# A change to a kernel

A Trainium2 kernel in raw Bass. Each change is traced through the code before it is run; then its result is given, and at the end why.

## The inputs

From the reference program:

~~~python
D_MODEL = 1024
BATCH = 1
SEQ = 256
DEPTH = 2
CHUNK = 64
CONV_K = 4
EPS = 1e-6
H_A = 4
DK_A = 128
DV_A = 128
H_B = 4
DK_B = 64
DV_B = 128
H_C = 4
DK_C = 64
DV_C = 128
GLA_RANK = 16
GLA_TAU = 16.0
QK_A = H_A * DK_A
V_A = H_A * DV_A
QK_B = H_B * DK_B
V_B = H_B * DV_B
QK_C = H_C * DK_C
V_C = H_C * DV_C
N_BRANCH = 3
BRANCH_WIDTH = V_A
IN_SPLITS = (QK_A, QK_A, V_A, V_A, H_A, H_A,
             QK_B, QK_B, V_B, V_B, H_B, H_B,
             QK_C, QK_C, V_C, V_C, GLA_RANK)
IN_WIDTH = sum(IN_SPLITS)
D_FF = 2816
N_EXPERTS = 8
TOP_K = 2
D_FF_EXPERT = 3584
N_DENSE = (DEPTH + 1) // 2
N_MOE = DEPTH // 2
kernel_name = "hybrid_deltanet_mlstm_gla_moe_adaln"
~~~

The reference program's inputs, by name, type and shape:

~~~text
x: float32 [1, 256, 1024]
c: float32 [1, 1024]
w_ada: float32 [2, 1024, 6144]
b_ada: float32 [2, 6144]
g_mix: float32 [2, 1024]
g_ffn: float32 [2, 1024]
g_final: float32 [1024]
w_in: float32 [2, 1024, 5152]
conv_a: float32 [2, 4, 1536]
a_log: float32 [2, 4]
dt_bias: float32 [2, 4]
norm_a: float32 [2, 128]
conv_b: float32 [2, 4, 512]
b_i: float32 [2, 4]
b_f: float32 [2, 4]
norm_b: float32 [2, 128]
w_gla2: float32 [2, 16, 256]
b_gla: float32 [2, 256]
norm_c: float32 [2, 128]
w_br: float32 [2, 3, 512, 1024]
w_mg: float32 [2, 3, 1024, 1024]
b_mg: float32 [2, 3, 1024]
w_o: float32 [2, 1024, 1024]
w1_d: float32 [1, 1024, 2816]
w3_d: float32 [1, 1024, 2816]
w2_d: float32 [1, 2816, 1024]
w_router: float32 [1, 1024, 8]
b_router: float32 [1, 8]
w1_e: float32 [1, 8, 1024, 3584]
w3_e: float32 [1, 8, 1024, 3584]
w2_e: float32 [1, 8, 3584, 1024]
~~~

## The kernel

This version passes the check below. Parts that the changes do not touch are left out, as marked.

~~~python
from contextlib import ExitStack
import numpy as np
import concourse.bass as bass
from concourse import mybir
F32 = mybir.dt.float32
U32 = mybir.dt.uint32
ACT = mybir.ActivationFunctionType
ALU = mybir.AluOpType
X = mybir.AxisListType.X
P = 128
D = 1024
KD = D // P
SEQ = 256
NT = SEQ // P
L = 64
NCH = SEQ // L
H = 4
DEPTH = 2
W512 = 512
NEG = -1.0e30
EPS = 1e-6
D_FF = 2816
N_EXP = 8
D_FFE = 3584
RING = 7
NBANK = 4
# ... lines 27 to 43 left out
        for hf in range(2):
            plan += [("mg", l, g, k, hf) for k in range(2)] + [("br", l, g, hf)]
    for hf in range(2):
        plan += [("wo", l, k, hf) for k in range(2)]
    return plan
def ffn_widths(dff):
    return [W512] * (dff // W512) + ([dff % W512] if dff % W512 else [])
def job_plan(l):
# ... lines 52 to 79 left out
        for hf in range(2):
            j += [(n, l, g, hf, t) for t in range(NT) for n in ("mg", "br")]
    j += [("mT", l, t, q) for t in range(NT) for q in range(2)]
# ... lines 83 to 99 stand in the diff
    with ExitStack() as ctx:
        sems = {}
        def S(name):
            if name not in sems:
                sems[name] = ctx.enter_context(nc.semaphore(name))
            return sems[name]
        def sb(name, shape, dt=F32):
            return ctx.enter_context(nc.sbuf_tensor(name, shape, dt))
        ring = sb("ring", [P, RING, 4, W512])
        xs = sb("xs", [P, NT, D])
        mod = sb("mod", [P, 4, D])
        hT = sb("hT", [P, KD, SEQ])
# ... lines 112 to 119 left out
        ones = sb("ones", [P, P])
# ... lines 121 to 134 left out
        st = sb("st", [P, 64])
        comb = sb("comb", [P, NT, 8])
        scal = sb("scal", [P, 12, NT, 16])
        WORK = 25650
        work = sb("work", [P, WORK])
        used = [0]
# ... lines 141 to 158 left out
        lt_at = used[0]
        LT = wk(NT * 512, NT, 512)
        AT = wk(NT * 512, NT, 512)
        WB = wk(NT * 512, NT, 512)
# ... lines 163 to 168 stand in the diff
        vb = wk(NT * 512, NT, 512)
        uu_at = used[0]
# ... lines 171 to 175 left out
        kw = wk(NT * 256, NT, 256)
        keC = wk(NT * 256, NT, 256)
        qg = wk(2 * SEQ, 2, SEQ)
        keT = wk(2 * SEQ, 2, SEQ)
# ... lines 180 to 185 left out
        grow = zA.rearrange("p t n -> p (t n)")
# ... lines 187 to 190 left out
        mg_s = [XB[:, 0, :], XB[:, 1, :]]
        merged = work[:, 12 * SEQ:12 * SEQ + NT * D].rearrange("p (t d) -> p t d", t=NT)
        mT = work[:, uu_at:uu_at + NT * D].rearrange("p (k i) -> p k i", i=SEQ)
# ... lines 194 to 200 stand in the diff
            return scal[:, kind, :, a:a + n]
        def at(where, t=None, n=4):
# ... lines 203 to 212 left out
        spB = sb("spB", [P, NCH, 4])
# ... lines 214 to 219 stand in the diff
        order = []
        for l in range(DEPTH):
            order += job_plan(l)
# ... lines 223 to 245 stand in the diff
            sp.dma_start(xs[:], x[0].rearrange("(t p) d -> p t d", p=P)).then_inc(S("x_landed"), 16)
            n = 0
            def slab(src, width=W512, kt=4):
                nonlocal n
                if n >= RING:
                    sp.wait_ge(S("slab_used"), n - RING + 1)
                sp.dma_start(ring[:, n % RING, 0:kt, 0:width],
                             src.rearrange("(k p) n -> p k n", p=P)).then_inc(S(f"slab{n % RING}"), 16)
# ... lines 254 to 259 stand in the diff
                        slab(rows4(w_ada[l], key[2], key[3]))
                    elif key[0] == "in":
                        slab(rows4(w_in[l], key[2], key[3]))
# ... lines 263 to 268 left out
                if l == 0:
                    for f, wd in enumerate(ffn_widths(D_FF)):
# ... lines 271 to 294 stand in the diff
        @block.gpsimd
        def _(pool):
# ... lines 297 to 300 left out
            def chain(ins):
                k[0] += 1
                ins.then_inc(S("pool_chain"), 1)
                pool.wait_ge(S("pool_chain"), k[0])
            chain(pool.memset(ident[:], 0.0))
            chain(pool.affine_select(out=ident[:], in_=ident[:], compare_op=ALU.not_equal, fill=1.0, base=0,
                                     pattern=[[-1, P]], channel_multiplier=1))
# ... lines 308 to 310 left out
            chain(pool.affine_select(out=sv, in_=sv, compare_op=ALU.is_ge, fill=0.0, base=0,
                                     pattern=[[-L, 2], [0, L]], channel_multiplier=1))
# ... lines 313 to 326 left out
            chain(pool.affine_select(out=half[:], in_=half[:], compare_op=ALU.is_ge, fill=0.0, base=L - 1,
                                     pattern=[[L, 2], [0, P]], channel_multiplier=-1))
            chain(pool.memset(lev_m[:], 0.0))
            for lev in range(6):
# ... lines 331 to 334 left out
                chain(pool.affine_select(out=v, in_=v, compare_op=ALU.is_ge, fill=0.0, base=0,
                                         pattern=[[-2 * b, q], [0, b]], channel_multiplier=1))
                chain(pool.affine_select(out=v, in_=v, compare_op=ALU.is_ge, fill=0.0, base=b - 1,
                                         pattern=[[2 * b, q], [0, b]], channel_multiplier=-1))
# ... lines 339 to 345 left out
            chain(pool.memset(cf16[:], -1.0))
# ... lines 347 to 352 stand in the diff
                    pool.wait_ge(S("x_ready"), 2 * NT)
                def small(dst, src):
                    pool.dma_start(dst, src).then_inc(S("small_landed"), 16)
# ... lines 356 to 377 left out
                pool.wait_ge(S("h_ready"), (2 * l + 1) * NT)
# ... lines 379 to 382 left out
                pool.dma_start(grow, g_ffn[l:l + 1, :].broadcast_to([P, D])).then_inc(S("gffn_landed"), 16)
                pool.wait_ge(S("y_branch"), l * 6 + 4)
# ... lines 385 to 391 stand in the diff
        def _(pe):
            nj = [0]
            ns = [0]
            lows = [0]
            def begin(key):
                i = nj[0]
                assert order[i] == key, (order[i], key)
                if i >= NBANK:
                    pe.wait_ge(S(f"bank_free{i % NBANK}"), i // NBANK)
                return banks[i % NBANK]
            def end(ins):
                nj[0] += 1
                ins.then_inc(S("mm_done"), 1)
            def slab_at(i):
                pe.wait_ge(S(f"slab{i % RING}"), 16 * (i // RING + 1))
                return ring[:, i % RING]
            def take():
                ns[0] += 1
                return slab_at(ns[0] - 1)
            def mm(o, a, b, start, stop, **kw):
                return pe.matmul(o, a, b, start=start, stop=stop, skip_group_check=True, **kw)
            def T(o, a):
                n = a.shape[0]
                return pe.transpose(o, a, ident[0:n, 0:n])
# ... lines 416 to 422 left out
            def over_d(o, act_t, slabs, wd=W512):
                for k in range(KD):
                    ins = mm(o[:, 0:wd], act_t[:, k, :], slabs[k // 4][:, k % 4, 0:wd], k == 0, k == KD - 1)
                return ins
# ... lines 427 to 436 left out
            pending = []
            def release(n):
                pending.append((nj[0], n))
# ... lines 440 to 445 stand in the diff
            def transposes(key, src_of, n=4):
                o = begin(key)
# ... lines 448 to 452 left out
            pe.transpose(banks[7][:, 0:8], crow[:], ident[0:8, 0:8]).then_inc(S("c_turned"), 1)
            pe.wait_ge(S("cact_ready"), 1)
            for l in range(DEPTH):
# ... lines 456 to 646 left out
                for hf in range(2):
# ... lines 648 to 651 left out
                    release(2)
                flush()
# ... lines 654 to 783 stand in the diff
            def chain(ins):
                k[0] += 1
                ins.then_inc(S("act_chain"), 1)
                act.wait_ge(S("act_chain"), k[0])
            def job(key):
                act.wait_ge(S("mm_done"), JOB[key] + 1)
                return banks[JOB[key] % NBANK]
            def free(key, ins):
                ins.then_inc(S(f"bank_free{JOB[key] % NBANK}"), 1)
            def done(name, ins, n=1):
                ins.then_inc(S(name), n)
# ... lines 795 to 808 left out
            for l in range(DEPTH):
# ... lines 810 to 823 left out
                            act.sem_inc(S(f"bank_free{JOB[('hT', l, which, t, q)] % NBANK}"), 1)
# ... lines 825 to 828 left out
                act.sem_inc(S(f"bank_free{JOB[('gT', l)] % NBANK}"), 1)
# ... lines 830 to 933 left out
                for g in range(3):
                    for hf in range(2):
                        for t in range(NT):
# ... lines 937 to 941 left out
                            act.sem_inc(S(f"bank_free{JOB[key] % NBANK}"), 1)
                            act.sem_inc(S("mgate_ready"), 1)
                            m += 1
                for t in range(NT):
                    for q in range(2):
# ... lines 947 to 949 left out
                        act.sem_inc(S(f"bank_free{JOB[key] % NBANK}"), 1)
                        act.sem_inc(S("mT_ready"), 1)
                act.wait_ge(S("x_ready"), (2 * l + 1) * NT)
                rms(l, 1)
# ... lines 954 to 1005 stand in the diff
        def _(v):
            k = [0]
            def chain(ins):
                k[0] += 1
                ins.then_inc(S("dve_chain"), 1)
                v.wait_ge(S("dve_chain"), k[0])
            def job(key):
                v.wait_ge(S("mm_done"), JOB[key] + 1)
                return banks[JOB[key] % NBANK]
            def fr(key):
                v.sem_inc(S(f"bank_free{JOB[key] % NBANK}"), 1)
# ... lines 1017 to 1025 left out
                    v.sem_inc(S("h_ready"), 1)
# ... lines 1027 to 1034 left out
            for l in range(DEPTH):
# ... lines 1036 to 1330 left out
                if l == 0:
                    widths = ffn_widths(D_FF)
                    for f, wd in enumerate(widths):
                        for t in range(NT):
                            key = ("ffn", l, "w3", f, t)
                            b = job(key)
                            v.wait_ge(S("silu_ready"), f * NT + t + 1)
                            if f > 0:
                                v.wait_ge(S("gT_ready"), (f - 1) * NT + t + 1)
                            chain(tt(fg[t][:, 0:wd], fs[t][:, 0:wd], b[:, 0:wd]))
                            fr(key)
                            v.sem_inc(S("g_ready"), 1)
                    v.wait_ge(S("down_done"), NT * len(widths))
                    for t in range(NT):
                        for hf in range(2):
                            residual(facc_ps[2 * t + hf][:], 3, t, hf, Dm[:, 0, :])
# ... lines 1347 to 1362 stand in the diff
                        other = rep(lg[:, t, :], 8)
                        chain(tt(cmp, other, mine, ALU.is_gt))
                        chain(tt(eq, other, mine, ALU.is_equal))
                        chain(tt(eq, eq, lower))
                        chain(tt(cmp, cmp, eq, ALU.add))
                        chain(v.tensor_reduce(sel[:, t, :], cmp, X, ALU.add))
# ... lines 1369 to 1374 stand in the diff
                        chain(tt(comb[:, t, :], comb[:, t, :], sel[:, t, :]))
                        chain(v.tensor_reduce(top[:, t:t + 1], comb[:, t, :], X, ALU.add))
# ... lines 1377 to 1411 stand in the diff
                v.sem_inc(S("x_ready"), 1)
# ... lines 1413 to 1419 stand in the diff
        "w1_d", "w3_d", "w2_d", "w_router", "b_router", "w1_e", "w3_e", "w2_e"]
def kernel(**inputs):
# ... lines 1422 to 1427 left out
    for name in _INS:
        a = _np.ascontiguousarray(inputs[name])
        arrays[f"in_{name}_dram"] = a
        args.append(nc.dram_tensor(f"in_{name}_dram", a.shape, _mybir.dt.from_np(a.dtype), kind="ExternalInput").ap())
    args.append(nc.dram_tensor("out_0_dram", (1, SEQ, D), F32, kind="ExternalOutput").ap())
# ... lines 1433 to 1435 left out
~~~

## The check

Each version is built for the chip and then run in the instruction-level simulator with its race detector on. The run must end, and the outputs must be finite and agree with the reference within bounds. A version can fail by a data race, a semaphore race, a deadlock, NaN or inf, wrong values, a read of memory that it has not written, or a refusal by the build. The simulator fills memory that was never written with NaN and refuses most reads of bytes that still belong to an earlier tile.

## Change 1, to the kernel above

~~~diff
--- before.py
+++ after.py
@@ -83,17 +83,34 @@
     j += [("wo", l, hf, t) for hf in range(2) for t in range(NT)]
     j += [("hT", l, 1, t, q) for t in range(NT) for q in range(2)]
     if l % 2 == 1:
-        j += [("router", l)]
+        j += [("router", l), ("rank", l)]
     return j
 def ffn_jobs(widths):
-    j, last = [], None
-    for f in range(len(widths)):
-        for t in range(NT):
-            j += [("w1", f, t), ("w3", f, t)]
-            if last is not None:
-                j += [("gT", *last)]
-            last = (f, t)
-    return j + [("gT", *last)]
+    j = []
+    for f in range(len(widths) + 1):
+        if f < len(widths):
+            j += [("w1", f, t) for t in range(NT)]
+        if f > 0:
+            j += [("gT", f - 1, t) for t in range(NT)]
+        if f < len(widths):
+            j += [("w3", f, t) for t in range(NT)]
+    return j
+NF = D_FFE // W512
+CAP = P
+BLOCKS = SEQ // CAP
+EXPERT_JOBS = [("xg", 0), ("xg", 1)] + [("sc", t, hf) for t in range(NT) for hf in range(2)] + [("pwt",)]
+for _f in range(NF + 1):
+    if _f < NF:
+        EXPERT_JOBS.append(("w1", _f))
+    if _f > 0:
+        EXPERT_JOBS.append(("gT", _f - 1))
+    if _f < NF:
+        EXPERT_JOBS.append(("w3", _f))
+MJOB = {k: i for i, k in enumerate(EXPERT_JOBS)}
+JPER = len(EXPERT_JOBS)
+JBLOCK = N_EXP * JPER + 2 * NT
+SPER = 6 * NF
+MRING = 14
 def hybrid_kernel(nc, x, c, w_ada, b_ada, g_mix, g_ffn, g_final, w_in, conv_a, a_log, dt_bias, norm_a,
                   conv_b, b_i, b_f, norm_b, w_gla2, b_gla, norm_c, w_br, w_mg, b_mg, w_o,
                   w1_d, w3_d, w2_d, w_router, b_router, w1_e, w3_e, w2_e, out):
@@ -163,6 +180,7 @@
         AC = wk(NT * 512, NT, 512)
         Dm = wk(NT * 512, NT, 512)
         DT = wk(NT * 512, NT, 512)
+        lb_at = used[0]
         LB = wk(NT * 512, NT, 512)
         XB = wk(NT * 512, NT, 512)
         ktok = wk(NT * 512, NT, 512)
@@ -194,7 +212,17 @@
         fs = [ktok[:, i, :] for i in range(2)]
         fg = [vb[:, i, :] for i in range(2)]
         fgT = [LB[:, i, :].rearrange("p (f i) -> p f i", f=4) for i in range(2)]
-        facc = work[:, lt_at:lt_at + NT * D].rearrange("p (t d) -> p t d", t=NT)
+        h_words = NT * D
+        extra = work[:, h_words:h_words + (MRING - RING) * 2048].rearrange("p (s k n) -> p s k n", s=MRING - RING, k=4)
+        assert h_words + (MRING - RING) * 2048 <= lb_at
+        facc = work[:, uu_at:uu_at + NT * D].rearrange("p (t d) -> p t d", t=NT)
+        y = XB.rearrange("p t n -> p (t n)")
+        xgT = hT.rearrange("p k i -> p (k i)")[:, 0:D].rearrange("p (k i) -> p k i", i=P)
+        pick = kw[:, 0, :].rearrange("p (t c) -> p t c", t=NT)
+        pickw = kw[:, 1, :].rearrange("p (t c) -> p t c", t=NT)
+        pwT = keC[:, 0, :]
+        slot_no = [keT[:, 0, 0:P], keT[:, 0, P:2 * P]]
+        route = XB.rearrange("p t n -> p (t n)")
         RAW, AB_, EX, LG, SP, CUM, TOT = 0, 1, 2, 3, 4, 5, 6
         Z1, Z2, BJ, ZE, AJ = (7, 0), (7, 4), (7, 8), (7, 12), (8, 0)
         def sc(kind, a=0, n=16):
@@ -214,6 +242,10 @@
         spc = sb("spc", [P, NCH, 2])
         aeC = sb("aeC", [P, 2, NCH])
         dB = sb("dB", [P, NT, 4])
+        sel = sb("sel", [P, NT, 8])
+        rank = sb("rank", [P, NT, 8])
+        before = sb("before", [P, P])
+        over = sb("over", [P, 1], mybir.dt.int32)
         ssA = sb("ssA", [P, NT, 8])
         banks = [ctx.enter_context(nc.psum_tensor(f"bank{i}", [P, 512], F32)) for i in range(8)]
         facc_ps = banks[4:8]
@@ -223,23 +255,19 @@
             if l == 0:
                 order += [("ffn", l) + k for k in ffn_jobs(ffn_widths(D_FF))]
         JOB = {k: i for i, k in enumerate(order)}
-        moe_jobs = ffn_jobs(ffn_widths(D_FFE))
-        while len(moe_jobs) % NBANK:
-            moe_jobs.append(("pad",))
-        MJOB = {k: i for i, k in enumerate(moe_jobs)}
         MOE_BASE = len(order)
         while MOE_BASE % NBANK:
             MOE_BASE += 1
         PAD0 = MOE_BASE - len(order)
-        def rows(n, o=1):
-            return n
+        assert JPER % NBANK == 0 and JBLOCK % NBANK == 0 and SPER % MRING == 0
         def bc3(ap, n):
             return ap.rearrange("p (a o) -> p a o", o=1).broadcast_to([ap.shape[0], ap.shape[1], n])
         def rep(ap, n):
             return ap.rearrange("p (o w) -> p o w", o=1).broadcast_to([ap.shape[0], n, ap.shape[1]])
         def h4(ap, w=128):
             return ap.rearrange("p (h d) -> p h d", d=w)
-        ld = {}
+        def mslot(i):
+            return ring[:, i] if i < RING else extra[:, i - RING]
         block = ctx.enter_context(nc.Block())
         @block.sync
         def _(sp):
@@ -254,6 +282,10 @@
                 n += 1
             def rows4(w, k, col, width=W512):
                 return w[k * 512:(k + 1) * 512, col:col + width]
+            def down_slabs(f):
+                wd = ffn_widths(D_FF)[f]
+                for hf in range(2):
+                    slab(w2_d[0, f * W512:f * W512 + wd, hf * W512:(hf + 1) * W512], kt=wd // P)
             for l in range(DEPTH):
                 for key in slab_plan(l):
                     if key[0] == "ada":
@@ -271,24 +303,33 @@
                         for w in (w1_d, w3_d):
                             for k in range(2):
                                 slab(rows4(w[0], k, f * W512, wd), wd)
-                        for hf in range(2):
-                            slab(w2_d[0, f * W512:f * W512 + wd, hf * W512:(hf + 1) * W512], kt=wd // P)
-            base = n
-            per = 6 * (D_FFE // W512)
-            assert per % RING == 0
-            with sp.Fori(0, N_EXP) as e:
-                m = 0
-                for f in range(D_FFE // W512):
-                    srcs = [w[0, bass.ds(e, 1), k * 512:(k + 1) * 512, f * W512:(f + 1) * W512]
-                            for w in (w1_e, w3_e) for k in range(2)]
-                    srcs += [w2_e[0, bass.ds(e, 1), f * W512:(f + 1) * W512, hf * W512:(hf + 1) * W512]
-                             for hf in range(2)]
-                    for src in srcs:
-                        slot = (base + m) % RING
-                        sp.wait_ge(S("slab_used"), e * per + (base + m - RING + 1))
-                        sp.dma_start(ring[:, slot, :, :],
-                                     src.rearrange("o (k p) n -> p (o k) n", p=P)).then_inc(S(f"slab{slot}"), 16)
-                        m += 1
+                        if f:
+                            down_slabs(f - 1)
+                    down_slabs(f)
+            total = n
+            def experts(blk):
+                with sp.Fori(0, N_EXP) as e:
+                    m = [0]
+                    def mslab(w, r0, c0):
+                        i = m[0]
+                        m[0] += 1
+                        sp.wait_ge(S("mslab_used"), e * SPER + (blk * N_EXP * SPER + i + 1))
+                        src = w[0, bass.ds(e, 1), r0:r0 + 512, c0:c0 + W512].rearrange("o (k p) n -> p (o k) n", p=P)
+                        sp.dma_start(mslot(i % MRING), src).then_inc(S(f"mslab{i % MRING}"), 16)
+                    for f in range(NF + 1):
+                        if f < NF:
+                            for w in (w1_e, w3_e):
+                                for k in range(2):
+                                    mslab(w, k * 512, f * W512)
+                        if f > 0:
+                            for hf in range(2):
+                                mslab(w2_e, (f - 1) * W512, hf * W512)
+            sp.wait_ge(S("slab_used"), total)
+            sp.wait_ge(S("h_ready"), 2 * DEPTH * NT)
+            experts(0)
+            sp.wait_ge(S("route_ready"), 1)
+            with sp.If(sp.value_load(over[0:1, 0:1], min_val=0, max_val=1) > 0):
+                experts(1)
             sp.wait_ge(S("y_ready"), 2)
             sp.dma_start(out[0].rearrange("(t p) d -> p t d", p=P), xs[:]).then_inc(S("out_stored"), 16)
             sp.wait_ge(S("out_stored"), 16)
@@ -347,6 +388,9 @@
             chain(pool.memset(bias16[:], 0.0))
             chain(pool.memset(mB[:], 0.0))
             chain(pool.memset(st[:], 0.0))
+            chain(pool.memset(before[:], 1.0))
+            chain(pool.affine_select(out=before[:], in_=before[:], compare_op=ALU.is_ge, fill=0.0, base=-1,
+                                     pattern=[[1, P]], channel_multiplier=-1))
             pool.memset(cst[:, 4:8], 0.0).then_inc(S("consts_ready"), 1)
             for l in range(DEPTH):
                 if l:
@@ -385,7 +429,10 @@
                 for g in range(3):
                     pool.dma_start(bmg[32 * g:32 * g + 1, :], b_mg[l, g:g + 1, :]).then_inc(S("bmg_landed"), 16)
             pool.wait_ge(S("h_ready"), 2 * DEPTH * NT)
-            pool.dma_start(grow, g_final.rearrange("(o d) -> o d", o=1).broadcast_to([P, D])) \
+            for b in range(BLOCKS):
+                pool.iota(slot_no[b], pattern=[[1, P]], base=b * CAP, channel_multiplier=0,
+                          allow_small_or_imprecise_dtypes=True).then_inc(S("slots_ready"), 1)
+            pool.dma_start(mod[:, 0, :], g_final.rearrange("(o d) -> o d", o=1).broadcast_to([P, D])) \
                 .then_inc(S("gfinal_landed"), 16)
         SMALLS = 21 * 16
         @block.tensor
@@ -440,6 +487,8 @@
                 if len(pending) > 1:
                     flush()
             def flush():
+                if not pending:
+                    return
                 upto, n = pending.pop(0)
                 pe.wait_ge(S("mm_done"), upto)
                 pe.sem_inc(S("slab_used"), n)
@@ -654,130 +703,142 @@
                 make_hT(1)
                 if l == 0:
                     widths = ffn_widths(D_FF)
-                    last = None
-                    def turn(f, t):
-                        pe.wait_ge(S("g_ready"), f * NT + t + 1)
-                        o = begin(("ffn", l, "gT", f, t))
-                        for i in range(widths[f] // P):
-                            ins = T(o[:, i * P:(i + 1) * P], fg[t][:, i * P:(i + 1) * P])
-                        end(ins)
-                    def down(f, t):
-                        if t == 0:
-                            slabs[f] = [slab_at(slabs[f]), slab_at(slabs[f] + 1)]
-                        s = slabs[f]
-                        pe.wait_ge(S("gT_ready"), f * NT + t + 1)
+                    def up(name, f):
+                        u = [take(), take()]
+                        for t in range(NT):
+                            o = begin(("ffn", l, name, f, t))
+                            end(over_d(o, hT[:, :, t * P:(t + 1) * P], u, widths[f]))
+                        release(2)
+                    def turn(f):
+                        for t in range(NT):
+                            pe.wait_ge(S("g_ready"), f * NT + t + 1)
+                            o = begin(("ffn", l, "gT", f, t))
+                            for i in range(widths[f] // P):
+                                ins = T(o[:, i * P:(i + 1) * P], fg[t][:, i * P:(i + 1) * P])
+                            end(ins)
+                    def down(f):
+                        s = [take(), take()]
                         kt = widths[f] // P
-                        for hf in range(2):
-                            for k in range(kt):
-                                ins = mm(facc_ps[2 * t + hf][:], fgT[t][:, k, :], s[hf][:, k, :], f == 0 and k == 0,
-                                         f == len(widths) - 1 and k == kt - 1)
-                        ins.then_inc(S("down_done"), 1)
-                    slabs = {}
-                    steps = [(f, t) for f in range(len(widths)) for t in range(NT)]
-                    for i, (f, t) in enumerate(steps):
-                        if t == 0:
-                            u = [take() for _ in range(4)]
-                            slabs[f] = ns[0]
-                            ns[0] += 2
-                        for j, name in enumerate(("w1", "w3")):
-                            o = begin(("ffn", l, name, f, t))
-                            end(over_d(o, hT[:, :, t * P:(t + 1) * P], u[2 * j:2 * j + 2], widths[f]))
-                        upto = nj[0]
-                        if t == 1 and f >= 1:
-                            pe.wait_ge(S("down_done"), 2 * f)
-                            pe.sem_inc(S("slab_used"), 2)
-                        if i > 0:
-                            turn(*steps[i - 1])
-                            down(*steps[i - 1])
-                        if t == 1:
-                            pe.wait_ge(S("mm_done"), upto)
-                            pe.sem_inc(S("slab_used"), 4)
-                    turn(*steps[-1])
-                    down(*steps[-1])
-                    pe.wait_ge(S("down_done"), 2 * len(widths))
-                    pe.sem_inc(S("slab_used"), 2)
+                        for t in range(NT):
+                            pe.wait_ge(S("gT_ready"), f * NT + t + 1)
+                            for hf in range(2):
+                                for k in range(kt):
+                                    ins = mm(facc_ps[2 * t + hf][:], fgT[t][:, k, :], s[hf][:, k, :],
+                                             f == 0 and k == 0, f == len(widths) - 1 and k == kt - 1)
+                            ins.then_inc(S("down_done"), 1)
+                        flush()
+                        pe.wait_ge(S("down_done"), NT * (f + 1))
+                        pe.sem_inc(S("slab_used"), 2)
+                    for f in range(len(widths) + 1):
+                        if f < len(widths):
+                            up("w1", f)
+                        if f > 0:
+                            turn(f - 1)
+                        if f < len(widths):
+                            up("w3", f)
+                        if f > 0:
+                            down(f - 1)
                 else:
                     o = begin(("router", l))
                     for t in range(NT):
                         for k in range(KD):
                             ins = mm(o[:, 8 * t:8 * t + 8], hT[:, k, t * P:(t + 1) * P], wrt[:, k, :], k == 0, k == KD - 1)
                     end(ins)
+                    pe.wait_ge(S("sel_ready"), 1)
+                    o = begin(("rank", l))
+                    mm(o[:, 0:8], before[:], sel[:, 0, :], True, True)
+                    mm(o[:, 8:16], before[:], sel[:, 1, :], True, False)
+                    mm(o[:, 8:16], ones[:], sel[:, 0, :], False, True)
+                    mm(o[:, 16:24], ones[:], sel[:, 0, :], True, False)
+                    end(mm(o[:, 16:24], ones[:], sel[:, 1, :], False, True))
             for i in range(PAD0):
                 pe.wait_ge(S(f"bank_free{nj[0] % NBANK}"), nj[0] // NBANK)
                 pe.wait_ge(S("mm_done"), nj[0])
                 pe.sem_inc(S("mm_done"), 1)
                 nj[0] += 1
             assert nj[0] == MOE_BASE
-            NF = D_FFE // W512
-            per, base, jper = 6 * NF, ns[0], len(moe_jobs)
-            pe.sem_inc(S("edown_done"), NT)
-            with pe.Fori(0, N_EXP) as e:
-                cnt = [0]
-                def mbegin(key):
-                    i = MJOB[key]
-                    assert i == cnt[0]
-                    pe.wait_ge(S(f"bank_free{i % NBANK}"), e * (jper // NBANK) + (MOE_BASE + i) // NBANK)
+            flush()
+            pe.sem_inc(S("mslab_used"), MRING)
+            def expert_block(blk):
+                jb = MOE_BASE + blk * JBLOCK
+                def mbegin(e, i):
+                    pe.wait_ge(S(f"bank_free{i % NBANK}"), e * (JPER // NBANK) + (jb + i) // NBANK)
                     return banks[i % NBANK]
-                def mend(ins):
-                    cnt[0] += 1
+                def scatter(e, i0):
+                    pe.wait_ge(S("ey_ready"), e + (blk * (N_EXP + 1) + 1))
+                    for t in range(NT):
+                        for hf in range(2):
+                            o = mbegin(e, i0 + 2 * t + hf)
+                            mm(o[:], pwT[:, t * P:(t + 1) * P], y[:, hf * W512:(hf + 1) * W512], True, True) \
+                                .then_inc(S("mm_done"), 1)
+                with pe.Fori(0, N_EXP) as e:
+                    got, rel = [0], []
+                    def mtake():
+                        i = got[0]
+                        got[0] += 1
+                        pe.wait_ge(S(f"mslab{i % MRING}"), e * (16 * SPER // MRING)
+                                   + (blk * N_EXP * 16 * SPER // MRING + 16 * (i // MRING + 1)))
+                        return mslot(i % MRING)
+                    def mfree():
+                        if rel:
+                            pe.wait_ge(*rel.pop(0))
+                            pe.sem_inc(S("mslab_used"), 2)
+                    def mup(name, f):
+                        u = [mtake(), mtake()]
+                        i = MJOB[(name, f)]
+                        o = mbegin(e, i)
+                        over_d(o, xgT, u).then_inc(S("mm_done"), 1)
+                        mfree()
+                        rel.append((S("mm_done"), e * JPER + (jb + i + 1)))
+                    def mturn(f):
+                        pe.wait_ge(S("eg_ready"), e * NF + (blk * N_EXP * NF + f + 3))
+                        o = mbegin(e, MJOB[("gT", f)])
+                        for i in range(4):
+                            ins = T(o[:, i * P:(i + 1) * P], fg[f % 2][:, i * P:(i + 1) * P])
+                        ins.then_inc(S("mm_done"), 1)
+                    def mdown(f):
+                        s = [mtake(), mtake()]
+                        pe.wait_ge(S("egT_ready"), e * NF + (blk * N_EXP * NF + f + 3))
+                        if f == 0:
+                            pe.wait_ge(S("ybank_free"), e + (blk * N_EXP + 1))
+                        for hf in range(2):
+                            for k in range(4):
+                                ins = mm(facc_ps[hf][:], fgT[f % 2][:, k, :], s[hf][:, k, :], f == 0 and k == 0,
+                                         f == NF - 1 and k == 3)
+                        ins.then_inc(S("edown_done"), 1)
+                        mfree()
+                        rel.append((S("edown_done"), e * NF + (blk * N_EXP * NF + f + 3)))
+                    pe.wait_ge(S("pick_ready"), e + (blk * N_EXP + 1))
+                    for q in range(2):
+                        o = mbegin(e, MJOB[("xg", q)])
+                        for k in range(4):
+                            for t in range(NT):
+                                ins = mm(o[:, k * P:(k + 1) * P], h[:, t, (4 * q + k) * P:(4 * q + k + 1) * P],
+                                         pick[:, t, :], t == 0, t == NT - 1)
+                        ins.then_inc(S("mm_done"), 1)
+                    scatter(e, MJOB[("sc", 0, 0)])
+                    o = mbegin(e, MJOB[("pwt",)])
+                    for t in range(NT):
+                        ins = T(o[:, t * P:(t + 1) * P], pickw[:, t, :])
                     ins.then_inc(S("mm_done"), 1)
-                got = [0]
-                def mtake():
-                    got[0] += 1
-                    return mslab(got[0] - 1)
-                def mslab(i):
-                    i += base
-                    pe.wait_ge(S(f"slab{i % RING}"), e * (16 * per // RING) + 16 * (i // RING + 1))
-                    return ring[:, i % RING]
-                def mturn(f, t):
-                    pe.wait_ge(S("eg_ready"), e * (NT * NF) + (NT + f * NT + t + 1))
-                    o = mbegin(("gT", f, t))
-                    for i in range(4):
-                        ins = T(o[:, i * P:(i + 1) * P], fg[t][:, i * P:(i + 1) * P])
-                    mend(ins)
-                def mdown(f, t):
-                    if t == 0:
-                        slabs[f] = [mslab(slabs[f]), mslab(slabs[f] + 1)]
-                    s = slabs[f]
-                    pe.wait_ge(S("egT_ready"), e * (NT * NF) + (NT + f * NT + t + 1))
-                    if f == 0:
-                        pe.wait_ge(S("facc_free"), e * NT + t + 1)
-                    for hf in range(2):
-                        for k in range(4):
-                            ins = mm(facc_ps[2 * t + hf][:], fgT[t][:, k, :], s[hf][:, k, :], f == 0 and k == 0,
-                                     f == NF - 1 and k == 3)
-                    ins.then_inc(S("edown_done"), 1)
-                steps = [(f, t) for f in range(NF) for t in range(NT)]
-                slabs = {}
-                for i, (f, t) in enumerate(steps):
-                    if t == 0:
-                        u = [mtake() for _ in range(4)]
-                        slabs[f] = got[0]
-                        got[0] += 2
-                    for j, name in enumerate(("w1", "w3")):
-                        o = mbegin((name, f, t))
-                        mend(over_d(o, hT[:, :, t * P:(t + 1) * P], u[2 * j:2 * j + 2]))
-                    upto = cnt[0]
-                    if t == 1 and f >= 1:
-                        pe.wait_ge(S("edown_done"), e * (NT * NF) + (NT + 2 * f))
-                        pe.sem_inc(S("slab_used"), 2)
-                    if i > 0:
-                        pf, pt = steps[i - 1]
-                        mturn(pf, pt)
-                        mdown(pf, pt)
-                    if t == 1:
-                        pe.wait_ge(S("mm_done"), e * jper + (MOE_BASE + upto))
-                        pe.sem_inc(S("slab_used"), 4)
-                pf, pt = steps[-1]
-                mturn(pf, pt)
-                mdown(pf, pt)
-                pe.wait_ge(S("edown_done"), e * (NT * NF) + (NT + 2 * (pf + 1)))
-                pe.sem_inc(S("slab_used"), 2)
-                while cnt[0] < jper:
-                    pe.wait_ge(S(f"bank_free{cnt[0] % NBANK}"), e * (jper // NBANK) + (MOE_BASE + cnt[0]) // NBANK)
-                    pe.wait_ge(S("mm_done"), e * jper + (MOE_BASE + cnt[0]))
-                    pe.sem_inc(S("mm_done"), 1)
-                    cnt[0] += 1
+                    pe.wait_ge(S("xgT_ready"), e * 2 + (blk * N_EXP * 2 + 2))
+                    for f in range(NF + 1):
+                        if f < NF:
+                            mup("w1", f)
+                        if f > 0:
+                            mturn(f - 1)
+                        if f < NF:
+                            mup("w3", f)
+                        if f > 0:
+                            mdown(f - 1)
+                    mfree()
+                pe.wait_ge(S("pwT_ready"), blk * (N_EXP + 1) + N_EXP + 1)
+                scatter(N_EXP, 0)
+            pe.sem_inc(S("edown_done"), 2)
+            expert_block(0)
+            pe.wait_ge(S("route_ready"), 1)
+            with pe.If(pe.value_load(over[0:1, 0:1], min_val=0, max_val=1) > 0):
+                expert_block(1)
         @block.scalar
         def _(act):
             k = [0]
@@ -954,52 +1015,80 @@
                 copy_hT(1)
                 if l == 0:
                     widths = ffn_widths(D_FF)
-                    steps = [(f, t) for f in range(len(widths)) for t in range(NT)]
-                    def gT_copy(f, t):
-                        key = ("ffn", l, "gT", f, t)
-                        b = job(key)
+                    def gT_copy(f):
+                        for t in range(NT):
+                            key = ("ffn", l, "gT", f, t)
+                            b = job(key)
+                            if f > 0:
+                                act.wait_ge(S("down_done"), (f - 1) * NT + t + 1)
+                            kt = widths[f] // P
+                            chain(act.activation(fgT[t][:, 0:kt, :],
+                                                 b[:, 0:widths[f]].rearrange("p (a b) -> p a b", b=P), ACT.Copy))
+                            act.sem_inc(S(f"bank_free{JOB[key] % NBANK}"), 1)
+                            act.sem_inc(S("gT_ready"), 1)
+                    for f in range(len(widths) + 1):
+                        if f < len(widths):
+                            for t in range(NT):
+                                key = ("ffn", l, "w1", f, t)
+                                b = job(key)
+                                if f > 0:
+                                    act.wait_ge(S("g_ready"), (f - 1) * NT + t + 1)
+                                done("silu_ready", act.activation(fs[t][:, 0:widths[f]], b[:, 0:widths[f]], ACT.Silu))
+                                act.wait_ge(S("silu_ready"), f * NT + t + 1)
+                                act.sem_inc(S(f"bank_free{JOB[key] % NBANK}"), 1)
                         if f > 0:
-                            act.wait_ge(S("down_done"), f * NT + t - 1)
-                        kt = widths[f] // P
-                        chain(act.activation(fgT[t][:, 0:kt, :], b[:, 0:widths[f]].rearrange("p (a b) -> p a b", b=P),
-                                             ACT.Copy))
-                        act.sem_inc(S(f"bank_free{JOB[key] % NBANK}"), 1)
-                        act.sem_inc(S("gT_ready"), 1)
-                    for i, (f, t) in enumerate(steps):
-                        b = job(("ffn", l, "w1", f, t))
-                        if f > 0:
-                            act.wait_ge(S("g_ready"), (f - 1) * NT + t + 1)
-                        done("silu_ready", act.activation(fs[t][:, 0:widths[f]], b[:, 0:widths[f]], ACT.Silu))
-                        act.wait_ge(S("silu_ready"), f * NT + t + 1)
-                        act.sem_inc(S(f"bank_free{JOB[('ffn', l, 'w1', f, t)] % NBANK}"), 1)
-                        if i > 0:
-                            gT_copy(*steps[i - 1])
-                    gT_copy(*steps[-1])
+                            gT_copy(f - 1)
             act.wait_ge(S("route_in"), 1)
             done("route_exp", act.activation(comb[:], comb[:], ACT.Exp))
-            NF = D_FFE // W512
-            jper = len(moe_jobs)
-            act.sem_inc(S("egT_ready"), NT)
-            with act.Fori(0, N_EXP) as e:
-                def mjob(key):
-                    act.wait_ge(S("mm_done"), e * jper + (MOE_BASE + MJOB[key] + 1))
-                    return banks[MJOB[key] % NBANK]
-                def mcopy(f, t):
-                    b = mjob(("gT", f, t))
-                    act.wait_ge(S("edown_done"), e * (NT * NF) + (f * NT + t + 1))
-                    act.activation(fgT[t], h4(b[:]), ACT.Copy).then_inc(S("egT_ready"), 1)
-                    act.wait_ge(S("egT_ready"), e * (NT * NF) + (NT + f * NT + t + 1))
-                    act.sem_inc(S(f"bank_free{MJOB[('gT', f, t)] % NBANK}"), 1)
-                steps = [(f, t) for f in range(NF) for t in range(NT)]
-                for i, (f, t) in enumerate(steps):
-                    b = mjob(("w1", f, t))
-                    act.wait_ge(S("eg_ready"), e * (NT * NF) + (f * NT + t + 1))
-                    act.activation(fs[t], b[:], ACT.Silu).then_inc(S("esilu_ready"), 1)
-                    act.wait_ge(S("esilu_ready"), e * (NT * NF) + (f * NT + t + 1))
-                    act.sem_inc(S(f"bank_free{MJOB[('w1', f, t)] % NBANK}"), 1)
-                    if i > 0:
-                        mcopy(*steps[i - 1])
-                mcopy(*steps[-1])
+            act.sem_inc(S("egT_ready"), 2)
+            def expert_block(blk):
+                jb = MOE_BASE + blk * JBLOCK
+                fb = blk * N_EXP * NF
+                with act.Fori(0, N_EXP) as e:
+                    def mjob(i):
+                        act.wait_ge(S("mm_done"), e * JPER + (jb + i + 1))
+                        return banks[i % NBANK]
+                    def mfree(i):
+                        act.sem_inc(S(f"bank_free{i % NBANK}"), 1)
+                    for q in range(2):
+                        i = MJOB[("xg", q)]
+                        b = mjob(i)
+                        act.activation(xgT[:, 4 * q:4 * q + 4, :], h4(b[:]), ACT.Copy).then_inc(S("xgT_ready"), 1)
+                        act.wait_ge(S("xgT_ready"), e * 2 + (blk * N_EXP * 2 + q + 1))
+                        mfree(i)
+                    i = MJOB[("pwt",)]
+                    b = mjob(i)
+                    act.activation(pwT, b[:, 0:SEQ], ACT.Copy).then_inc(S("pwT_ready"), 1)
+                    act.wait_ge(S("pwT_ready"), e + (blk * (N_EXP + 1) + 2))
+                    mfree(i)
+                    for f in range(NF + 1):
+                        if f < NF:
+                            i = MJOB[("w1", f)]
+                            b = mjob(i)
+                            act.wait_ge(S("eg_ready"), e * NF + (fb + f + 1))
+                            act.activation(fs[f % 2], b[:], ACT.Silu).then_inc(S("esilu_ready"), 1)
+                            act.wait_ge(S("esilu_ready"), e * NF + (fb + f + 1))
+                            mfree(i)
+                        if f > 0:
+                            i = MJOB[("gT", f - 1)]
+                            b = mjob(i)
+                            act.wait_ge(S("edown_done"), e * NF + (fb + f))
+                            act.activation(fgT[(f - 1) % 2], h4(b[:]), ACT.Copy).then_inc(S("egT_ready"), 1)
+                            act.wait_ge(S("egT_ready"), e * NF + (fb + f + 2))
+                            mfree(i)
+                    act.wait_ge(S("edown_done"), e * NF + (fb + NF + 2))
+                    for hf in range(2):
+                        act.activation(y[:, hf * W512:(hf + 1) * W512], facc_ps[hf][:], ACT.Copy) \
+                            .then_inc(S("ey_half"), 1)
+                    act.wait_ge(S("ey_half"), e * 2 + (blk * N_EXP * 2 + 2))
+                    act.sem_inc(S("ybank_free"), 1)
+                    act.sem_inc(S("ey_ready"), 1)
+            act.sem_inc(S("ybank_free"), 1)
+            act.wait_ge(S("route_ready"), 1)
+            expert_block(0)
+            with act.If(act.value_load(over[0:1, 0:1], min_val=0, max_val=1) > 0):
+                act.wait_ge(S("y_zero"), 2)
+                expert_block(1)
             act.wait_ge(S("x_ready"), 2 * NT * DEPTH)
             rms(DEPTH, 0)
         @block.vector
@@ -1347,16 +1436,15 @@
                         v.sem_inc(S("x_ready"), 1)
                 else:
                     b = job(("router", l))
-                    lg = LT[:, 0, 0:16].rearrange("p (t n) -> p t n", n=8)
+                    lg = route[:, 0:16].rearrange("p (t n) -> p t n", n=8)
                     chain(tt(lg, b[:, 0:16].rearrange("p (t n) -> p t n", n=8), rep(brt[:], NT), ALU.add))
                     fr(("router", l))
-                    cmp = LT[:, 0, 64:128].rearrange("p (a b) -> p a b", b=8)
-                    eq = LT[:, 0, 128:192].rearrange("p (a b) -> p a b", b=8)
-                    lower = LT[:, 0, 192:256].rearrange("p (a b) -> p a b", b=8)
+                    cmp = route[:, 64:128].rearrange("p (a b) -> p a b", b=8)
+                    eq = route[:, 128:192].rearrange("p (a b) -> p a b", b=8)
+                    lower = route[:, 192:256].rearrange("p (a b) -> p a b", b=8)
                     chain(v.memset(lower, 0.0))
                     for i in range(1, 8):
                         chain(v.memset(lower[:, i, 0:i], 1.0))
-                    sel = LT[:, 0, 256:272].rearrange("p (t n) -> p t n", n=8)
                     top = st[:, 32:34]
                     for t in range(NT):
                         mine = bc3(lg[:, t, :], 8)
@@ -1369,6 +1457,7 @@
                         chain(v.tensor_scalar(sel[:, t, :], sel[:, t, :], 2.0, None, ALU.is_lt))
                         chain(v.tensor_reduce(top[:, t:t + 1], lg[:, t, :], X, ALU.max))
                         chain(v.tensor_scalar(comb[:, t, :], lg[:, t, :], top[:, t:t + 1], None, ALU.subtract))
+                    v.sem_inc(S("sel_ready"), 1)
                     v.sem_inc(S("route_in"), 1)
                     v.wait_ge(S("route_exp"), 1)
                     for t in range(NT):
@@ -1377,35 +1466,57 @@
                         chain(v.reciprocal(top[:, t:t + 1], top[:, t:t + 1]))
                         chain(v.tensor_scalar(comb[:, t, :], comb[:, t, :], top[:, t:t + 1], None, ALU.mult))
                     chain(v.memset(facc, 0.0))
-            NF = D_FFE // W512
-            jper = len(moe_jobs)
-            v.sem_inc(S("facc_free"), NT)
+                    b = job(("rank", l))
+                    chain(v.tensor_copy(rank[:], b[:, 0:16].rearrange("p (t n) -> p t n", n=8)))
+                    chain(v.tensor_reduce(top[:, 0:1], b[:, 16:24], X, ALU.max))
+                    fr(("rank", l))
+                    chain(v.tensor_scalar(over[:], top[:, 0:1], float(CAP), None, ALU.is_gt))
             for i in range(len(order), MOE_BASE):
                 v.wait_ge(S("mm_done"), i + 1)
                 v.sem_inc(S(f"bank_free{i % NBANK}"), 1)
-            v.sem_inc(S("eg_ready"), NT)
-            with v.Fori(0, N_EXP) as e:
-                for f in range(NF):
-                    for t in range(NT):
-                        i = MJOB[("w3", f, t)]
-                        v.wait_ge(S("mm_done"), e * jper + (MOE_BASE + i + 1))
-                        v.wait_ge(S("esilu_ready"), e * (NT * NF) + (f * NT + t + 1))
-                        v.wait_ge(S("egT_ready"), e * (NT * NF) + (f * NT + t + 1))
-                        v.tensor_tensor(fg[t], fs[t], banks[i % NBANK][:], ALU.mult).then_inc(S("eg_ready"), 1)
-                        v.wait_ge(S("eg_ready"), e * (NT * NF) + (NT + f * NT + t + 1))
+            v.wait_ge(S("slots_ready"), BLOCKS)
+            def expert_block(blk):
+                jb = MOE_BASE + blk * JBLOCK
+                fb = blk * N_EXP * NF
+                def add_scattered(e, i0):
+                    for t in range(NT):
+                        for hf in range(2):
+                            i = i0 + 2 * t + hf
+                            v.wait_ge(S("mm_done"), e * JPER + (jb + i + 1))
+                            dst = facc[:, t, hf * W512:(hf + 1) * W512]
+                            v.tensor_tensor(dst, dst, banks[i % NBANK][:], ALU.add).then_inc(S("facc_done"), 1)
+                            v.wait_ge(S("facc_done"), e * (2 * NT) + (blk * 2 * NT * (N_EXP + 1) + 2 * t + hf + 1))
+                            v.sem_inc(S(f"bank_free{i % NBANK}"), 1)
+                chain(v.memset(y, 0.0))
+                if blk == 0:
+                    chain(v.memset(pwT, 0.0))
+                v.sem_inc(S("y_zero"), 1)
+                v.sem_inc(S("ey_ready"), 1)
+                v.sem_inc(S("pwT_ready"), 1)
+                if blk == 0:
+                    v.sem_inc(S("route_ready"), 1)
+                with v.Fori(0, N_EXP) as e:
+                    for t in range(NT):
+                        v.tensor_scalar(pick[:, t, :], slot_no[blk], rank[:, t, bass.ds(e, 1)],
+                                        sel[:, t, bass.ds(e, 1)], ALU.is_equal, ALU.mult)
+                        ins = v.tensor_scalar(pickw[:, t, :], slot_no[blk], rank[:, t, bass.ds(e, 1)],
+                                              comb[:, t, bass.ds(e, 1)], ALU.is_equal, ALU.mult)
+                    ins.then_inc(S("pick_ready"), 1)
+                    add_scattered(e, MJOB[("sc", 0, 0)])
+                    for f in range(NF):
+                        i = MJOB[("w3", f)]
+                        v.wait_ge(S("mm_done"), e * JPER + (jb + i + 1))
+                        v.wait_ge(S("esilu_ready"), e * NF + (fb + f + 1))
+                        v.wait_ge(S("egT_ready"), e * NF + (fb + f + 1))
+                        v.tensor_tensor(fg[f % 2], fs[f % 2], banks[i % NBANK][:], ALU.mult) \
+                            .then_inc(S("eg_ready"), 1)
+                        v.wait_ge(S("eg_ready"), e * NF + (fb + f + 3))
                         v.sem_inc(S(f"bank_free{i % NBANK}"), 1)
-                for i, key in enumerate(moe_jobs):
-                    if key == ("pad",):
-                        v.wait_ge(S("mm_done"), e * jper + (MOE_BASE + i + 1))
-                        v.sem_inc(S(f"bank_free{i % NBANK}"), 1)
-                v.wait_ge(S("edown_done"), e * (NT * NF) + (NT + NT * NF))
-                for t in range(NT):
-                    for hf in range(2):
-                        dst = facc[:, t, hf * 512:(hf + 1) * 512]
-                        v.scalar_tensor_tensor(dst, facc_ps[2 * t + hf][:], comb[:, t, bass.ds(e, 1)], dst,
-                                               ALU.mult, ALU.add).then_inc(S("facc_done"), 1)
-                    v.wait_ge(S("facc_done"), e * (2 * NT) + (2 * t + 2))
-                    v.sem_inc(S("facc_free"), 1)
+                add_scattered(N_EXP, 0)
+            v.sem_inc(S("eg_ready"), 2)
+            expert_block(0)
+            with v.If(v.value_load(over[0:1, 0:1], min_val=0, max_val=1) > 0):
+                expert_block(1)
             for t in range(NT):
                 chain(tt(facc[:, t, :], facc[:, t, :], mod[:, 3, :]))
                 chain(tt(xs[:, t, :], xs[:, t, :], facc[:, t, :], ALU.add))
@@ -1413,7 +1524,7 @@
             v.wait_ge(S("gfinal_landed"), 16)
             for t in range(NT):
                 v.wait_ge(S("rstd_ready"), 2 * DEPTH * NT + t + 1)
-                chain(stt(xs[:, t, :], xs[:, t, :], st[:, 4 * t + 3:4 * t + 4], grow, ALU.mult, ALU.mult))
+                chain(stt(xs[:, t, :], xs[:, t, :], st[:, 4 * t + 3:4 * t + 4], mod[:, 0, :], ALU.mult, ALU.mult))
                 v.sem_inc(S("y_ready"), 1)
 _INS = ["x", "c", "w_ada", "b_ada", "g_mix", "g_ffn", "g_final", "w_in", "conv_a", "a_log", "dt_bias", "norm_a",
         "conv_b", "b_i", "b_f", "norm_b", "w_gla2", "b_gla", "norm_c", "w_br", "w_mg", "b_mg", "w_o",
~~~

### Trace

1. Hunks in order.
 - Job plan: adds ("rank", l), a w1/gT/w3 `ffn_jobs` order, and EXPERT_JOBS.
 - Layout: `extra` slots over work, `facc` to uu_at, y/route over XB, xgT over hT, pick/pickw in kw, pwT in keC, slot_no in keT.
 - New tensors: sel, rank, before, over.
 - sync: down slabs follow the next up slabs; the expert loop uses `mslab*`, then a conditional second block.
 - gpsimd: `before` mask, iota, g_final into mod[:, 0].
 - tensor, scalar, vector: dense rewrite, expert_block, scatter.

2. Constants. NF = 3584/512 = 7. EXPERT_JOBS: 2+4+1 = 7, then 3·7 = 21, so JPER = 28 and 28 % 4 = 0. JBLOCK = 224+4 = 228, and 228 % 4 = 0. SPER = 42, and 42 % 14 = 0. Per-slot increments per expert are 16·42/14 = 48, an integer. The asserts hold.

3. Dense slab order. sync for f: w1(2), w3(2), then down(f-1)(2), and after the loop down(f) for the last f. PE takes w1 f, w3 f, down f-1 in the same order; the final trip takes down(last). Widths are five of 512 and one of 256, so the last kt is 2. Release: up w1 appends a pending entry, flushed once a second is appended. In down(f-1), `flush()` pops w3's entry, then 2 more are added after down_done. Pending holds one after w1 and w1 is flushed at w3, so the increments keep use order. At down the unreleased slabs are w3 f (2) and down (2). At the next w1 f+1, pending is empty. Ring depth 7 covers the maximum held, 4 to 6, so the prefetch advances.

4. Dense banks. Trip 0: w1 t0,t1 (banks b,b+1), w3 t0,t1 (b+2,b+3). Trip 1: w1, gT0, w3. Can gT(f-1) wait circularly? Its g_ready needs w3(f-1), issued one trip earlier. w1(f) reuses banks freed by w1/gT earlier. Scalar runs w1 f (waits g_ready of f-1), then gT_copy(f-1), which waits for down_done (f-2)·2+t+1; PE issued down(f-2) in the previous trip. Vector's multiply for f-1 waits gT_ready for (f-2), which scalar performed before. No cycle. fg[t] overwrite by vector at f waits gT_ready (f-1)·NT+t+1, which matches. In fs, act waits g_ready. Closed by those three lines.

5. Rank job. It is the last of `order`. PE waits sel_ready 1, which vector raises after `chain` on both tiles. The matmul computes before.T @ sel: before[p, i] holds 1 where i - p - 1 >= 0, so tokens strictly earlier than i are counted; correct. Tile 1 adds ones.T @ sel0. Do the starts clear another group? All groups share one bank: cols 0:8 finish, then 8:16 start+accumulate, then 16:24 start+accumulate; sequential, so a later clear removes bits only, not data. `over` = max count > 128, written as int32 1 or 0. `sel` and `before` are fresh tensors; `before` is guarded by consts_ready long before. `ones` is [P, P] and prebuilt. Good.

6. `top[:, 0:1]` is reused only after the reciprocal multiply is chained. comb is fully updated before `rank`, and rank/over writes are chained before route_ready.

7. Buffers after layer 1. What does `facc` overlap? uu_at..uu_at+2048 is mT's range; mT's readers (wo matmuls) finished before x_ready/hT. LB serves fgT, XB serves y. h_words = 2048, so `extra` covers words 2048..16384, asserted below lb_at. Does h sit at words 0..2047? The name h is in a left-out line; `h_words = NT * D` implies it. LT, AT, WB, AC, Dm, DT lie between lt_at and lb_at and may fall in extra. merged at words 3072..5119 lies in extra, its readers finished before. sync waits slab_used total and h_ready 2·DEPTH·NT before loading. That h_ready follows the last h write. Does anything still read the extra range after it? PE's make_hT reads h only. Vector's routing scratch moved from LT to route (XB). Dm[:, 0, :] is used by layer-0 residual; layer-1 wo residual and rms scratch come before h_ready. Could a scalar-side rms read remain? h requires rstd, so the sum of squares is complete.

8. grow is zA; the g_ffn load used it before h. If zA lies in extra, its reader is the h computation, before h_ready. g_final now goes to mod[:, 0, :] after h_ready 8. Is mod[:, 0] still needed? Vector's final use is mod[:, 3, :]; slots 0..2 would be mix and FFN modulation, used before h_ready, though the indices are in left-out lines.

9. Question: does the final rms(DEPTH, 0) write into a range in use? Its scratch is unseen. It runs after x_ready, when all expert work is finished on vector, which depends on PE scatter. Extra loads have landed since PE waited on them.

10. keT, kw, keC: slot_no is written by gpsimd after h_ready, past all layer-1 branch reads. iota twice on gpsimd into different columns, each incrementing slots_ready; vector waits 2. pick: vector waits slots_ready 2. Closed.

11. mslab counts. PE adds 14 at the start. Slab i waits e·42+i+1: i = 13 needs 14, satisfied; i = 14 needs 15, one increment beyond, covering two frees. Releases per expert: 14 mups and 7 mdowns, each 2, total 42, the trailing mfree finishing the list. Each mfree pops only the previous unit: in mup it runs before the append, so an order of used slabs follows take order (w1 f, w3 f, down f-1), the same as sync's. The last trip has only down. Good. mslab0's sixteen-steps: slot use number i//14+1, three per expert, 48 each. Could two DMAs be outstanding on one slot semaphore? A refill waits for release, after PE saw the landing. Good.

12. The 14 sem_inc follows `flush()` of the dense pending; total slabs must all be released for sync's `slab_used >= total`. Layer 1 flushes after wo; layer 0 down releases all. Good.

13. Bank positions. MOE_BASE is a multiple of 4, and JBLOCK too, so bank i%4 holds. mbegin wait: e·7 + (jb+i)//4. Job i's bank must have had (jb+i)//4 frees; each job frees once: xg by scalar, sc by vector, pwt by scalar, w1/gT scalar, w3 vector. Frees on one bank come from two engines; do increments arrive in job order? Job i+4's wait counts, and a job i+4 begins only after job i's count, so each bank has at most one job outstanding. Ordered. PAD0's releases come from vector.

14. mm_done from PE completes in program order, which the Trainium skill states for matmuls, so counts are exact. In scatter, `mm_done` values e·28+jb+i+1 match.

15. Scatter of expert e-1 inside e. PE waits ey_ready e+1 (vector's initial 1, then one per expert). For e = 0 it adds pwT (zero) @ y (zero). Both were memset and PE awaited: ey_ready increment follows chained memsets. The memset of y hits XB while `route` scratch is finished. pwT read guards: scalar overwrites pwT in job pwt after mm_done for pwt, issued after scatter in PE order, so the scatter's reads completed. y overwrite by scalar: after edown_done, PE-later than scatter. Fine.

16. pick/pickw overwrite by vector at e+1: vector passed w3 (6) of e, whose mm_done follows the pwt transpose and xg. Safe. xgT overwrite at e+1 by scalar follows mm_done of xg(e+1), after w3 matmuls. xgT in hT: first write waits mm_done beyond the router, whose reads of hT are complete.

17. pick_ready: `ins` carries it only on t=1's pickw; the three earlier vector instructions have no own semaphore. Does completion of the last imply the earlier ones? The skill says VectorE is a strict FIFO and each op drains before the next; in-order completion makes the last increment cover them. The rank/sel columns via `bass.ds(e, 1)` are [P, 1] scalars, and the passing code used comb the same way.

18. eg_ready: starts at 2. Vector f waits egT e·7+f+1 with an initial 2: f=0 and f=1 free, f=2 needs gT(0) copied. mturn waits f+3. Scalar w1 f needs eg e·7+f+1: f=2 needs multiply 0. edown_done initial 2: scalar copy f-1 waits fb+f, so f-1=2 needs 3, i.e. down(0). mdown waits egT f+3. Final y waits NF+2 = 9. All consistent.

19. ybank_free: scalar starts 1; mdown f=0 waits e+1. facc_ps banks 4,5 were last read by dense residual, ordered by x_ready through layer 1. One pair of groups per bank, start on k=0. bank 7's crow use is early.

20. PSUM read of facc_ps by scalar is after edown_done from PE. ey_half is two increments by scalar itself, awaited.

21. After the loop: pwT_ready wait N_EXP+1 = 9 (1 initial + 8). scatter(N_EXP, 0): e is Python 8; jobs 224..227 at jb. ey_ready 9. The facc_done formula e·4 + ... matches. For blk 1: ey_ready += 1 by vector, e+10; scalar blk 0 plus vector total 9, then +1. pwT_ready wait e+9·blk+2. mm_done jb shifts 228. Does vector zero y before PE's blk-0 final scatter? Vector first finishes add_scattered(8). y_zero 2 guards scalar.

22. value_load: PE, scalar and sync wait route_ready 1, raised after `over` is chained. Vector itself chained. Initial x: does PE's semaphore wait order a register load? It sits before the load. The If on every engine uses the same value.

23. Finding weighed: capacity 128 with a second block handles any count up to 256; counts stay inside BLOCKS. Weighted scatter: pwT[c, i] @ y[c] adds comb-weighted outputs; xg = h.T @ pick gathers rows, requiring h token-major at words 0..2047 untouched, and merged/LT ranges do not matter. facc memset is chained before the first add.

24. Riskiest access: the `extra` DMA over old work buffers, closed by `sp.wait_ge(S("h_ready"), 2 * DEPTH * NT)` and `<= lb_at`. The second riskiest is vb/ktok reuse beside facc at uu_at, printed as separate allocations. No failing line was found; the unseen aliases leave residual risk. The forecast is a pass.

Verdict before the run: it passes the check (chance of passing: 71 in 100).

### Result

The version deadlocked.

~~~text
DeadlockException: Deadlock detected!
simulate(): machine quiescent with 18 timeline(s) still parked — deadlock:
  core 0 I-6761: parked on SemWait { wait: SyncWait { sync_type: semaphore, id: 136, ant_name: Some("x_ready"), wait_mode: sem_ge_imm, wait_value: Some(8), wait_reg: None }, receive_overhead_ns: 8 }
  core 0 I-9565: parked on SemWait { wait: SyncWait { sync_type: semaphore, id: 212, ant_name: Some("dve_chain"), wait_mode: sem_ge_imm, wait_value: Some(755), wait_reg: None }, receive_overhead_ns: 7 }
  core 0 I-9591: parked on SemWait { wait: SyncWait { sync_type: semaphore, id: 97, ant_name: Some("barrier_Pool_Activation_PE_DVE_SP_release"), wait_mode: sem_ge_imm, wait_value: Some(1), wait_reg: None }, receive_overhead_ns: 12 }
[cut]
~~~

## Trying a fix

I-9565 waits for `dve_chain` 755. I-6761 waits for `x_ready` 8, which fits scalar's last printed wait, after both expert blocks; vector adds the missing `x_ready` only after chained work. The message is cut after the barrier wait. `chain` counts in Python: each traced call raises `k[0]`. The change's `chain(v.memset(y, 0.0))` is traced twice, once inside `v.If`. With `over` at 0 the second memset never runs, so the next chained instruction brings `dve_chain` to 754 but waits for 755. A repair must wait for this memset without the shared count. `y_zero` serves: the memset raises it, and the wait is `blk + 1`. Scalar's wait for 2 stays right. No other printed `chain` call is under an `If`; the `pwT` memset is traced for block 0 only.

~~~diff
--- before.py
+++ after.py
@@ -1488,8 +1488,8 @@
                             v.wait_ge(S("facc_done"), e * (2 * NT) + (blk * 2 * NT * (N_EXP + 1) + 2 * t + hf + 1))
                             v.sem_inc(S(f"bank_free{i % NBANK}"), 1)
-                chain(v.memset(y, 0.0))
+                v.memset(y, 0.0).then_inc(S("y_zero"), 1)
+                v.wait_ge(S("y_zero"), blk + 1)
                 if blk == 0:
                     chain(v.memset(pwT, 0.0))
-                v.sem_inc(S("y_zero"), 1)
                 v.sem_inc(S("ey_ready"), 1)
                 v.sem_inc(S("pwT_ready"), 1)
~~~

The traced and executed `dve_chain` counts now agree whether or not `v.If` is taken. `y_zero` gets one increment per executed block, so scalar's wait for 2 still follows the second memset's completion. Vector waits before raising `ey_ready`, so the zeros still precede PE's read. What remains is the part never reached: the last residual, `rms(DEPTH, 0)` with its unseen scratch, the scaling by `mod[:, 0, :]`, and the comparison of values. These leave a modest risk. Chance of passing: 87 in 100.

The patched version passed the check.

The pass confirms that the two edited places remove the deadlock, and everything after the branch now ran to the end with values in bounds; the patched version was not run on a chip. It cures the fault and gives up no overlap, since vector waited for the memset already. The try's "must" is too strict: a chained memset placed before `v.If`, where both paths run it, would keep the shared count true as well. If the branch was skipped here, as the try reads the hang, `expert_block(1)` was built but not exercised, so its counts rest on reading.

## Why change 1 failed

The deciding rule comes from the code: a wait whose count is kept at build time must be reached by the increments executed on each path. Before the change the printed code had no runtime branch, and the printed body of vector's `Fori` used waits written in terms of `e` instead of `chain`, so each printed `chain` call ran once per traced call. A chip would hang too whenever the branch is skipped (not run).

The trace in hindsight. Step 22 stopped short. It closed the branch with "The If on every engine uses the same value", which shows that engines agree but not that code after a skipped branch still has its counts. Step 21 tallied block 1 only as executed, and no step followed `k[0]` through `expert_block(1)`.

Of the grounds in step 17, the drain is the weak one: the Trainium skill's page on VectorE calls DRAIN "**not** a data-visibility fence", so it does not by itself prove that the last `pick_ready` increment covers the earlier writes; the in-order completion that the step also names does. The patched version keeps that form, which settles nothing about the chip.

Step 3's "4 to 6" held dense slabs recounts to at most 4: `w1` is flushed at the release of `w3`, and `w3` during `down`. Trip 0 has no `down`, so its `w3` is still pending at the next `w1`, against the step's "pending is empty", and is flushed at that release. The conclusion that the ring advances stands. Step 19's "One pair of groups per bank" is also miscounted: each expert opens one group in each of `facc_ps[0]` and `facc_ps[1]`, which does not change its result.

To carry over. When a helper that counts its semaphore waits at build time is called inside a runtime branch or loop, trace every path, the skipped one too: each later wait must be reachable with the increments that actually ran, and must not pass before the instruction that it guards has completed.
